# Transformer stack with gated convolution, three attentions, state-space scan and MLPs

A Trainium2 kernel in raw Bass, and a series of changes to it. Each change is traced through the code, then its result is given.

The kernel builds one instruction queue per engine in Python; `P.emit`, where it signals, and `P.dma` return a (semaphore, count) token, and `P.wait` puts a wait into a queue when that count is not yet known there. Weights stream in chunks through `RAW` (4 slots) and are split into a high part on ACT and a low part on DVE in `WH` and `WL` (4 slots); `gemm` multiplies them with a split activation in three PE products accumulated in the PSUM pairs of `G`. An evacuation function is called after the last K tile of each `gemm`, and small steps queued in `bg` are emitted between the weight halves. Four further PSUM banks `TB` are handed out by `bank` and returned with the token of their last reader. `phase` makes ACT, DVE and Pool wait for the engines' counts before buffers of a closed section are reused.

## The inputs

The reference program's inputs, by name, type and shape:

~~~text
x: float32 [1, 256, 2048]
even_norm: float32 [1, 2048]
even_w_in: float32 [1, 2048, 7168]
even_b_glu: float32 [1, 2048]
even_w_dw: float32 [1, 31, 1024]
even_b_dw: float32 [1, 1024]
even_conv_ln_g: float32 [1, 1024]
even_conv_ln_b: float32 [1, 1024]
even_w_pw: float32 [1, 1024, 1024]
even_b_pw: float32 [1, 1024]
even_w_out: float32 [1, 2048, 2048]
odd_norm: float32 [1, 2048]
odd_w_in: float32 [1, 2048, 2896]
odd_q_norm: float32 [1, 512]
odd_w_qb: float32 [1, 512, 2048]
odd_kv_norm: float32 [1, 256]
odd_w_uk: float32 [1, 16, 128, 256]
odd_w_uv: float32 [1, 16, 256, 128]
odd_w_iq: float32 [1, 512, 1024]
odd_ik_ln_g: float32 [1, 64]
odd_ik_ln_b: float32 [1, 64]
odd_w_out: float32 [1, 2048, 2048]
final_norm: float32 [2048]
norm_mix_2: float32 [2, 2048]
norm_mlp_2: float32 [2, 2048]
norm_final_2: float32 [2048]
a_w_in_2: float32 [1, 2048, 6144]
a_lambda_2: float32 [1, 4, 128]
a_subln_2: float32 [1, 256]
a_w_out_2: float32 [1, 2048, 2048]
b_a_re_2: float32 [1, 128, 64]
b_a_im_2: float32 [1, 128, 64]
b_log_dt_2: float32 [1, 128]
b_b_re_2: float32 [1, 128, 64, 16]
b_b_im_2: float32 [1, 128, 64, 16]
b_c_re_2: float32 [1, 128, 16, 64]
b_c_im_2: float32 [1, 128, 16, 64]
b_d_2: float32 [1, 2048]
b_w_glu_2: float32 [1, 2048, 4096]
c_w_in_2: float32 [0, 2048, 12288]
c_w_out_2: float32 [0, 4096, 2048]
mlp_w1_2: float32 [2, 2048, 8192]
mlp_w2_2: float32 [2, 8192, 2048]
~~~

## The kernel

This version passes the check below. Parts that the changes do not touch are left out, as marked.

~~~python
from collections import deque
from contextlib import ExitStack
import math
import numpy as np
import concourse.bass as bass
from concourse import mybir
ALU = mybir.AluOpType
ACT = mybir.ActivationFunctionType
AX = mybir.AxisListType
F32 = mybir.dt.float32
F32R = mybir.dt.float32r
I32 = mybir.dt.int32
EPS = 1e-6
NEG = -3.0e38
NR = 4
RS = 4
D = 2048
KTOP = 64
COLS = {}
_n = 0
for _name, _w in (("even_norm", 16), ("b_glu", 16), ("w_dw", 248), ("b_dw", 8), ("ln_g", 8), ("ln_b", 8),
                  ("b_pw", 8), ("odd_norm", 16), ("q_norm", 4), ("ik_g", 1), ("ik_b", 1), ("norm_mix", 32),
# ... lines 23 to 26 left out
NCOLS = _n
CONST = {"ident": (0, 128), "ones": (128, 128), "causal": (256, 384), "chunk": (640, 384), "iota": (1024, 256),
         "even": (1280, 1), "odd": (1281, 1)}
NCONST = 1282
class Prog:
    ENG = ("pe", "act", "dve", "pool", "sp")
# ... lines 33 to 36 left out
    def wait(self, e, waits):
        need = {}
        stack = [waits]
        while stack:
            w = stack.pop()
            if w is None:
                continue
            if isinstance(w, tuple) and len(w) == 2 and isinstance(w[0], str):
                need[w[0]] = max(need.get(w[0], 0), w[1])
            else:
                stack.extend(w)
        for s, v in need.items():
            if self.seen[e].get(s, 0) < v:
                self.seen[e][s] = v
                self.q[e].append(("wait", s, v))
    def emit(self, e, waits, fn, sig=True):
        self.wait(e, waits)
        self.q[e].append(("op", fn, e if sig else None, 1))
# ... lines 55 to 57 left out
        return None
    def dma(self, e, waits, out, in_, sem):
        self.wait(e, waits)
        self.q[e].append(("op", lambda g: g.dma_start(out, in_), sem, 16))
        self.count[sem] = self.count.get(sem, 0) + 16
        return (sem, self.count[sem])
    def now(self, *engines):
        return [(e, self.count[e]) for e in engines if self.count.get(e, 0)]
# ... lines 66 to 73 left out
def build_program(nc, t):
    P = Prog()
    top = ExitStack()
    def sb(name, shape, dt=F32, ctx=top):
        return ctx.enter_context(nc.sbuf_tensor(name, shape, dt))
    RAW = sb("RAW", [128, NR, 2048])
    WH = sb("WH", [128, RS, 1024], F32R)
    WL = sb("WL", [128, RS, 1024], F32R)
    X = sb("X", [128, 2, D])
    A1h = sb("A1h", [128, 16, 256], F32R)
    A1l = sb("A1l", [128, 16, 256], F32R)
    CV = sb("CV", [128, NCOLS])
    CID = sb("CID", [128, 256])
    ST = sb("ST", [128, 64])
    NS = sb("NS", [128, 64])
    DG = sb("DG", [128, 256])
    RB = sb("RB", [128, 256])
    G = [top.enter_context(nc.psum_tensor(f"G{i}", [128, 512], F32)) for i in range(4)]
    TB = [top.enter_context(nc.psum_tensor(f"T{i}", [128, 512], F32)) for i in range(4)]
    IDENT = CID[:, 0:128]
    ONES = CID[:, 128:256]
    def col(name, i=0, n=1):
        return CV[:, COLS[name] + i:COLS[name] + i + n]
    def act(out, in_, func, waits, scale=1.0, bias=0.0, accum=None):
        if accum is None:
            return P.emit("act", waits, lambda g: g.activation(out, in_, func, scale=scale, bias=bias))
        return P.emit("act", waits, lambda g: g.activation(out, in_, func, scale=scale, bias=bias, accum_out=accum))
    def tt(out, a, b, op, waits, e="dve"):
        return P.emit(e, waits, lambda g: g.tensor_tensor(out, a, b, op))
    def ts(out, a, s1, s2, op0, op1=None, waits=(), e="dve"):
        if op1 is None:
            return P.emit(e, waits, lambda g: g.tensor_scalar(out, a, s1, None, op0))
        return P.emit(e, waits, lambda g: g.tensor_scalar(out, a, s1, s2, op0, op1))
    def stt(out, a, s, b, op0, op1, waits):
        return P.emit("dve", waits, lambda g: g.scalar_tensor_tensor(out=out, in0=a, scalar=s, in1=b, op0=op0, op1=op1))
# ... lines 109 to 112 left out
    def rmax(out, a, waits, negate=False):
        return P.emit("dve", waits, lambda g: g.tensor_reduce(out, a, AX.X, ALU.max, negate=negate))
    def mm(out, lhsT, rhs, start, stop, waits=(), sig=False):
        return P.emit("pe", waits, lambda g: g.matmul(out, lhsT, rhs, start=start, stop=stop, skip_group_check=True), sig)
    def tr(out, in_, waits=(), sig=False):
        return P.emit("pe", waits, lambda g: g.transpose(out, in_, IDENT), sig)
    def split(hi, lo, src, waits, bank=True):
        a = act(hi, src, ACT.Copy, waits)
        return tt(lo, src, hi.bitcast(F32), ALU.subtract, [a, waits])
    bank_free = [None] * 4
    bank_live = [False] * 4
    bank_next = [0]
    def bank():
        i = bank_next[0] % 4
        bank_next[0] += 1
        assert not bank_live[i]
        bank_live[i] = True
        return i, TB[i], bank_free[i]
    def release(i, tok):
        bank_live[i] = False
        bank_free[i] = tok
    chunks = []
    def stream_gemm(tag, w, K, n0, N, first=0):
        kts = K // 128
        v = w.rearrange("(k p) n -> p k n", p=128)
# ... lines 138 to 142 left out
    C = {"val": 0, "gt": 1024, "ag": 2048, "q": 3072, "k": 4096, "v": 5120, "bg": 6144}
# ... lines 144 to 199 left out
    def issue_dmas(n=len(chunks)):
        while state["dma"] < n:
            c = state["dma"]
            if c >= NR and freed[c - NR] is None:
                return
            arrive[c] = P.dma("sp", freed[c - NR] if c >= NR else None, raw_view(c), chunks[c][1], f"w{c % NR}")
            state["dma"] += 1
    def split_next():
        n = state["split"]
        if n >= len(halves):
            return False
        c, h = halves[n]
        if arrive[c] is None or (n >= RS and half_read[n - RS] is None):
            return False
        N = chunks[c][2][1]
        src = RAW[:, c % NR, h * 2 * N:(h + 1) * 2 * N]
        hi, lo = WH[:, n % RS, 0:2 * N], WL[:, n % RS, 0:2 * N]
        old = half_read[n - RS] if n >= RS else None
        a = act(hi, src, ACT.Copy, [arrive[c], old])
        d = tt(lo, src, hi.bitcast(F32), ALU.subtract, [a, arrive[c], old])
        half_ready[n] = d
        state["split"] += 1
        if h == 1:
            freed[c] = [d]
            issue_dmas()
        return True
    def pump_stream():
        while split_next():
            pass
    soon = deque()
    bg = deque()
    def pump_bg(n):
        for _ in range(min(n, len(bg))):
            bg.popleft()()
    def flush_bg():
        pump_bg(len(bg))
    pair_free = [[None, None], [None, None]]
    pair_next = [0]
    def gemm(tag, Ah, Al, kts, fm, evac, ready, steps=0, kready=None, first=0):
        pp = pair_next[0] % 2
        pair_next[0] += 1
        B = G[2 * pp:2 * pp + 2]
        last = [None, None]
        P.wait("pe", ready)
        P.wait("pe", pair_free[pp])
        seen = 0
        for k0 in [(first + k) % kts for k in range(0, kts, 4)]:
            c = state["chunk"]
            assert chunks[c][0] == tag, (chunks[c][0], tag)
            N = chunks[c][2][1]
            for h in range(2):
                pump_stream()
                n = half_at[(c, h)]
                assert half_ready[n] is not None
                P.wait("pe", half_ready[n])
                for j in range(2):
                    kt = k0 + 2 * h + j
                    begin = seen == 0
                    seen += 1
                    if kready is not None:
                        P.wait("pe", kready(kt))
                    hi = WH[:, n % RS, j * N:(j + 1) * N]
                    lo = WL[:, n % RS, j * N:(j + 1) * N]
                    end = seen == kts
                    if fm:
                        for s in range(4):
                            o = B[s // 2][:, 256 * (s % 2):256 * (s % 2) + 256]
                            ws = slice(128 * s, 128 * s + 128)
                            mm(o, hi[:, ws], Ah[:, kt, :], begin and s % 2 == 0, False)
                            mm(o, hi[:, ws], Al[:, kt, :], False, False)
                            last[s // 2] = mm(o, lo[:, ws], Ah[:, kt, :], False, end,
                                              sig=s == 3 or (end and s % 2 == 1))
                    else:
                        for i in range(2):
                            o = B[i][:, 0:N]
                            tk = slice(128 * i, 128 * i + 128)
                            mm(o, Ah[:, kt, tk], hi, begin, False)
                            mm(o, Ah[:, kt, tk], lo, False, False)
                            last[i] = mm(o, Al[:, kt, tk], hi, False, end, sig=i == 1 or end)
                half_read[n] = last[1]
                if soon and seen > 2:
                    soon.popleft()()
                pump_bg(steps)
            state["chunk"] += 1
        for i in range(2):
            o = B[i][:, :].rearrange("p (a b) -> p a b", b=256) if fm else B[i][:, 0:N]
            pair_free[pp][i] = evac(o, i, last[i])
# ... lines 287 to 295 left out
    def phase():
        assert not bg
        pump_stream()
        tok = P.now("pe", "act", "dve", "pool")
        for e in ("act", "dve", "pool"):
            P.wait(e, tok)
        return tok
# ... lines 303 to 315 left out
    def transpose_scaled(src, kts, g, evac, waits):
        toks = []
        for k in range(0, kts, 2):
            n = min(2, kts - k)
            b, T, free = bank()
            for j in range(n):
                for i in range(2):
                    tok = tr(T[:, 256 * j + 128 * i:256 * j + 128 * i + 128], src[:, i, (k + j) * 128:(k + j) * 128 + 128],
                             [free, waits], sig=(j == n - 1 and i == 1))
            r = evac(k, T[:, 0:256 * n].rearrange("p (a b) -> p a b", b=256), n, tok)
            release(b, r)
            toks.append(r)
        return toks
    def to_A(Ah, Al, g, off=0):
        def ev(k, ap, n, tok):
            a = [act(Ah[:, off + k + j, :], ap[:, j, :], ACT.Copy, [tok], scale=g(k + j)) for j in range(n)]
            for j in range(n):
                d = stt(Al[:, off + k + j, :], ap[:, j, :], g(k + j), Ah[:, off + k + j, :].bitcast(F32),
                        ALU.mult, ALU.subtract, [a[-1], tok])
            return d
        return ev
    x_tok = [{}, {}]
    nrm = {"n": 0}
    def x_done():
        return [v for d_ in x_tok for v in d_.values()]
    def norm_steps(blk, ev, old=None):
        n0 = 512 * blk
        w = [x_tok[0][n0], x_tok[1][n0]]
        def squares():
            for i in range(2):
                b, T, free = bank()
                r = act(T[:, 0:512], X[:, i, n0:n0 + 512], ACT.Square, [w, free, old],
                        accum=NS[:, 4 * i + blk:4 * i + blk + 1])
                release(b, r)
                nrm["sq", i, blk] = r
        def turn(k):
            def run():
                b, T, free = bank()
                for j in range(2):
                    for i in range(2):
                        c = 128 * (4 * blk + k + j)
                        tok = tr(T[:, 256 * j + 128 * i:256 * j + 128 * i + 128], X[:, i, c:c + 128], [free, w],
                                 sig=j == 1 and i == 1)
                r = ev(4 * blk + k, T[:, 0:512].rearrange("p (a b) -> p a b", b=256), 2, tok)
                release(b, r)
                for j in range(2):
                    nrm["k", 4 * blk + k + j] = r
            return run
        return [squares] + ([turn(0), turn(2)] if ev is not None else [])
    def row_scales(cols_tok, rcol):
        b, T, free = bank()
        r = None
        for i in range(2):
            r = ts(DG[:, 128 * i:128 * i + 128], IDENT, rcol[:, i:i + 1], None, ALU.mult, waits=[cols_tok, nrm.get("dg")])
        for i in range(2):
            tk = mm(T[:, 128 * i:128 * i + 128], ONES, DG[:, 128 * i:128 * i + 128], True, True, [free, r], sig=i == 1)
        nrm["dg"] = tk
        r = vcopy(RB[:, :], T[:, 0:256], [tk])
        release(b, r)
        return r
    def norm_finish(rows=True, waits=()):
        sq = [nrm["sq", i, k] for i in range(2) for k in range(4)]
        S_ = NS[:, 0:8].rearrange("p (a b) -> p a b", b=4)
        r = P.emit("dve", [sq, waits], lambda g: g.tensor_reduce(NS[:, 8:10], S_, AX.X, ALU.add))
        r = ts(NS[:, 8:10], NS[:, 8:10], 1.0 / D, EPS, ALU.mult, ALU.add, [r])
        r = rsqrt_col(NS[:, 12:14], NS[:, 8:10], NS[:, 10:12], [r])
        r = tt(NS[:, 14:16], NS[:, 12:14], NS[:, 12:14], ALU.mult, [r])
        nrm["r"] = r
        if rows:
            rows_soon()
        return r
    def rows_soon():
        def run():
            nrm["rb"] = row_scales(nrm["r"], NS[:, 12:14])
        soon.append(run)
    RC = [NS[:, 12:13], NS[:, 13:14]]
    R2 = [NS[:, 14:15], NS[:, 15:16]]
    RB2 = RB[:, :].unsqueeze(1).to_broadcast([128, 2, 256])
    def kA(kt):
        return nrm["k", kt]
    def accumulate(n0, ev=None, scale=None, last=True, old=None):
        def run(ap, i, tok):
            xs = X[:, i, n0:n0 + 512]
            if scale is None:
                r = tt(xs, xs, ap, ALU.add, [tok, x_tok[i].get(n0)])
            else:
                r = stt(xs, ap, scale[i], xs, ALU.mult, ALU.add, [tok, x_tok[i].get(n0), nrm["r"]])
            x_tok[i][n0] = r
            if last and i == 1:
                bg.extend(norm_steps(n0 // 512, ev, old))
            return r
        return run
    def softmax(S, p, mask, scale, st, tok, extra=()):
        a = stt(p, S[:, 0:384], scale, mask, ALU.mult, ALU.add, [tok, extra])
        free = a
        m = [rmax(ST[:, st + i:st + i + 1], p[:, (0, 128)[i]:(128, 384)[i]], [a], negate=True) for i in range(2)]
        for i in range(2):
            v = p[:, (0, 128)[i]:(128, 384)[i]]
            e = act(v, v, ACT.Exp, [m[i]], bias=ST[:, st + i:st + i + 1], accum=ST[:, st + 2 + i:st + 3 + i])
        r = recip(ST[:, st + 4:st + 6], ST[:, st + 2:st + 4], [e])
        for i in range(2):
            v = p[:, (0, 128)[i]:(128, 384)[i]]
            d = ts(v, v, ST[:, st + 4 + i:st + 5 + i], None, ALU.mult, waits=[r])
        return free, d
    def transpose_p(p, tok):
        b, T, free = bank()
        tr(T[:, 0:128], p[:, 0:128], [free, tok])
        tr(T[:, 128:256], p[:, 128:256])
        tk = tr(T[:, 256:384], p[:, 256:384], sig=True)
        return b, T, tk
    c0 = P.dma("pool", None, CV[:, :], t["cols"], "m_cv")
    c1 = P.dma("pool", None, CID[:, :], t["consts"][:, 0:256], "m_id")
    xv = t["x"][0].rearrange("(i p) n -> p i n", p=128)
    for k in range(4):
        r = P.dma("sp", None, X[:, :, 512 * k:512 * k + 512], xv[:, :, 512 * k:512 * k + 512], f"m_x{k}")
        x_tok[0][512 * k] = x_tok[1][512 * k] = [r, c1]
        if k == 1:
            issue_dmas(1)
    issue_dmas()
    pump_stream()
    P.wait("act", c0)
    P.wait("dve", c0)
    for k in range(4):
        bg.extend(norm_steps(k, to_A(A1h, A1l, lambda k_: col("even_norm", k_)), c1))
    flush_bg()
    norm_finish()
    ph = phase()
    ctx = ExitStack()
    A2h = sb("A2h_e", [128, 16, 256], F32R, ctx)
    A2l = sb("A2l_e", [128, 16, 256], F32R, ctx)
    MK = sb("MK_e", [128, 384], ctx=ctx)
    U = sb("U", [128, 8, 286], ctx=ctx)
    Y = sb("Y", [128, 8, 256], ctx=ctx)
    BG = sb("BG", [128, 8, 256], ctx=ctx)
    SC = sb("SC_e", [128, 4, 384], ctx=ctx)
    ctxq = ExitStack()
    QT = sb("QT", [128, 8, 256], ctx=ctxq)
    KT = sb("KT", [128, 8, 256], ctx=ctxq)
    V = sb("V", [128, 2, 1024], ctx=ctxq)
    SG = SC[:, :, :].rearrange("p a b -> p (a b)")[:, 0:1024].rearrange("p (a b) -> p a b", b=256)
    mk = P.dma("pool", ph, MK[:, :], t["consts"][:, 256:640], "m_mk")
    z = P.emit("pool", None, lambda g: g.memset(U[:, :, 0:30], 0.0))
    sg_read = [None] * 2
    u_tok = [None] * 8
    def ev_gt(nb):
        def ev(ap, i, tok):
            g = SG[:, 2 * i:2 * i + 2, :]
            r = tt(g, ap, RB2, ALU.mult, [tok, sg_read[i], nrm["rb"]])
            for j in range(2):
                s = 2 * i + j
                sg_tok[i] = act(SG[:, s, :], SG[:, s, :], ACT.Sigmoid, [r], bias=col("b_glu", 8 + 4 * nb + s))
            return r
        return ev
    def ev_val(nb):
        def ev(ap, i, tok):
            c = 4 * nb + 2 * i
            f = tt(U[:, c:c + 2, 30:286], ap, RB2, ALU.mult, [tok, nrm["rb"]])
            for j in range(2):
                r = stt(U[:, c + j, 30:286], U[:, c + j, 30:286], col("b_glu", c + j), SG[:, 2 * i + j, :],
                        ALU.add, ALU.mult, [f, sg_tok[i]])
                u_tok[c + j] = r
            sg_read[i] = r
            return f
        return ev
    sg_tok = [None] * 2
    y_tok = [None] * 8
    def conv_step(j, c4):
        def run():
            for c in range(c4, c4 + 4):
                w = col("w_dw", 31 * c + j)
                if j == 0:
                    y_tok[c] = ts(Y[:, c, :], U[:, c, 0:256], w, col("b_dw", c), ALU.mult, ALU.add, [u_tok[c], z])
                else:
                    y_tok[c] = stt(Y[:, c, :], U[:, c, j:j + 256], w, Y[:, c, :], ALU.mult, ALU.add, [y_tok[c], z])
        return run
    for nb in range(2):
        gemm(f"gt{nb}", A1h, A1l, 16, True, ev_gt(nb), None, nb, kready=kA)
        gemm(f"val{nb}", A1h, A1l, 16, True, ev_val(nb), None, nb)
        bg.extend(conv_step(j, 4 * nb) for j in range(31))
    def ev_fm(dst, c0_, func=None, out_tok=None, waits=None, rows=True):
        def ev(ap, i, tok):
            o = dst[:, c0_ + 2 * i:c0_ + 2 * i + 2, :]
            r = tt(o, ap, RB2, ALU.mult, [tok, waits, nrm["rb"]]) if rows else act(o, ap, ACT.Copy, [tok, waits])
            f = act(o, o, func, [r]) if func is not None else r
            if out_tok is not None:
                out_tok.append(f)
            return r
        return ev
    def ev_tm(dst, n0, N=512, out_tok=None):
        def ev(ap, i, tok):
            r = act(dst[:, i, n0:n0 + N], ap[:, 0:N], ACT.Copy, [tok, nrm["r"]], scale=RC[i])
            if out_tok is not None:
                out_tok.append(r)
            return r
        return ev
    qkv = []
    for i in range(2):
        gemm(f"q{i}", A1h, A1l, 16, True, ev_fm(QT, 4 * i, out_tok=qkv), None, 1)
        gemm(f"k{i}", A1h, A1l, 16, True, ev_fm(KT, 4 * i, out_tok=qkv), None, 1)
        gemm(f"v{i}", A1h, A1l, 16, False, ev_tm(V, 512 * i, out_tok=qkv), None, 1)
    bgt = []
    gemm("bg0", A1h, A1l, 16, True, ev_fm(BG, 0, ACT.Silu, bgt), None, 1)
    sc_free = [None] * 4
    yb = []
    def moba(h):
# ... lines 521 to 523 left out
        def scores():
# ... lines 525 to 527 left out
            f, s["p"] = softmax(T, p, MK[:, :], 128.0 ** -0.5, 8 + 8 * n, tk, [mk, sc_free[n], sg_read])
            release(b, f)
        def turn():
            b, T, tk = transpose_p(p, s["p"])
            sc_free[n] = tk
            s["pT"] = act(pT, T[:, 0:384], ACT.Copy, [tk, sc_free[2 + n], sg_read])
            release(b, s["pT"])
        def pv():
            b, T, free = bank()
            mm(T[:, 0:256], V[:, 0, 128 * h:128 * h + 128], pT[:, 0:256], True, False, [free, s["pT"]])
            tk = mm(T[:, 128:256], V[:, 1, 128 * h:128 * h + 128], pT[:, 256:384], False, True, sig=True)
            sc_free[2 + n] = tk
            g = tt(BG[:, h, :], T[:, 0:256], BG[:, h, :], ALU.mult, [tk, bgt])
            release(b, g)
            yb.append(split(A2h[:, 8 + h, :], A2l[:, 8 + h, :], BG[:, h, :], [g]))
        return [scores, turn, pv]
    ms = [moba(h) for h in range(8)]
    for h in range(9):
        if h < 8:
            bg.append(ms[h][0])
        if h > 0:
            bg.append(ms[h - 1][1])
            bg.append(ms[h - 1][2])
    gemm("bg1", A1h, A1l, 16, True, ev_fm(BG, 4, ACT.Silu, bgt), None, 1)
    GA = U[:, :, 0:256]
    ga = []
    def ev_ga(nb):
        def ev(ap, i, tok):
            o = GA[:, 4 * nb + 2 * i:4 * nb + 2 * i + 2, :]
            r = tt(o, ap, RB2, ALU.mult, [tok, y_tok])
            ga.append(act(o, o, ACT.Silu, [r]))
            return r
        return ev
    LN = SC[:, :, :].rearrange("p a b -> p (a b)")
    MU, VAR, RSD = LN[:, 0:256], LN[:, 256:512], LN[:, 512:768]
    ln = {}
    def ln_sum(src, w):
        b, T, free = bank()
        for c in range(8):
            tk = mm(T[:, 0:256], ONES, src[:, c, :], c == 0, c == 7, [free, w], sig=c == 7)
        return b, T, tk
    def ln_mean():
        b, T, tk = ln_sum(Y, y_tok)
        ln["mu"] = ts(MU, T[:, 0:256], 1.0 / 1024, None, ALU.mult, waits=[tk, yb, sc_free])
        release(b, ln["mu"])
    def ln_center(c):
        def run():
            d = tt(Y[:, c:c + 4, :], Y[:, c:c + 4, :], MU.unsqueeze(1).to_broadcast([128, 4, 256]), ALU.subtract, ln["mu"])
            ln["q", c] = act(BG[:, c:c + 4, :], Y[:, c:c + 4, :], ACT.Square, [d, yb])
# ... lines 577 to 582 left out
    def ln_out(c):
        def run():
            d = tt(Y[:, c:c + 4, :], Y[:, c:c + 4, :], RSD.unsqueeze(1).to_broadcast([128, 4, 256]), ALU.mult, ln["r"])
            for k in range(c, c + 4):
                ln["y", k] = act(Y[:, k, :], Y[:, k, :], ACT.Silu, [d], scale=col("ln_g", k), bias=col("ln_b", k))
# ... lines 588 to 595 left out
    def ln_split(c):
        def run():
            for k in (c, c + 2):
                pwin[k // 2] = split(PWh[:, k:k + 2, :], PWl[:, k:k + 2, :], Y[:, k:k + 2, :],
                                     [ln["y", k], ln["y", k + 1], heads_done])
# ... lines 601 to 604 left out
    ya = []
    def ev_pw(nb):
        def ev(ap, i, tok):
            for j in range(2):
                c = 4 * nb + 2 * i + j
                r = stt(GA[:, c, :], ap[:, j, :], col("b_pw", c), GA[:, c, :], ALU.add, ALU.mult, [tok, ga])
            c = 4 * nb + 2 * i
            ya.append(split(A2h[:, c:c + 2, :], A2l[:, c:c + 2, :], GA[:, c:c + 2, :], [r]))
            return r
# ... lines 614 to 628 left out
    CKV = sb("CKV", [128, 2, 256], ctx=ctx)
    CKT = sb("CKT", [128, 2, 256], ctx=ctx)
    GT = sb("GT", [128, 16, 256], ctx=ctx)
    QT = sb("QT_o", [128, 16, 256], ctx=ctx)
    MM = sb("MM", [128, 384], ctx=ctx)
    MK = sb("MK_o", [128, 384], ctx=ctx)
    KG = sb("KG", [128, 256], ctx=ctx)
    Z = sb("Z", [128, 4416], ctx=ctx)
# ... lines 637 to 646 left out
    CQ = zv(2, 512)
    IK = zv(2, 128)
    IKT = zv(256)
    IQ = zv(8, 256)
    IW = zv(2, 16)
    SCR = zv(384)
    RL = zv(2, 128)
# ... lines 654 to 715 left out
    def index_head(h):
        def run():
            b, T, free = bank()
            r0 = 64 * (h % 2)
            l = IQ[r0:r0 + 64, h // 2, :]
            k = IKT[r0:r0 + 64, :]
            mm(T[:, 0:128], l[:, 0:128], k[:, 0:128], True, True, [free, iqt, ckr["ik"]])
            tk = mm(T[:, 128:384], l[:, 128:256], k, True, True, sig=True)
            rr = ts(T[:, 0:384], T[:, 0:384], 0.0, None, ALU.max, waits=[tk])
            r = stt(SCR[:, 0:128], T[:, 0:128], IW[:, 0, h:h + 1], SCR[:, 0:128], ALU.mult, ALU.add, [rr, sc_tok[0]])
            r = stt(SCR[:, 128:384], T[:, 128:384], IW[:, 1, h:h + 1], SCR[:, 128:384], ALU.mult, ALU.add,
                    [rr, sc_tok[0]])
            sc_tok[0] = r
            release(b, r)
        return run
    topk = {}
    def top_rows(i, w):
        c0_, c1_ = ((0, 128), (128, 384))[i]
        S = SCR[:, c0_:c1_]
        W = IQ[:, 2 * i:2 * i + 2, :].rearrange("p a b -> p (a b)")
        wk, eq = W[:, 0:c1_ - c0_], W[:, 256:256 + c1_ - c0_]
        M8 = ST[:, 32 + 8 * i:40 + 8 * i]
        cn = ST[:, 48 + 2 * i:49 + 2 * i]
        def run():
            src, r = S, [sc_tok[0], iq_dead]
            for n in range(KTOP // 8):
                r = P.emit("dve", r, lambda g, s_=src: g.max(M8, s_))
                if n < KTOP // 8 - 1:
                    r = P.emit("dve", r, lambda g, s_=src: g.match_replace(wk, M8, s_, NEG))
                    src = wk
            v = M8[:, 7:8]
            a = ts(wk, S, v, None, ALU.is_gt, waits=[r])
            r1 = P.emit("dve", [a], lambda g: g.tensor_reduce(cn, wk, AX.X, ALU.add))
            b_ = ts(eq, S, v, None, ALU.is_equal, waits=[r1])
            m = MM[:, c0_:c1_]
            sc = P.emit("dve", [b_], lambda g: g.tensor_tensor_scan(m, eq, eq, cn, ALU.bypass, ALU.add))
            topk[i] = (wk, eq, m, c0_, c1_, sc)
        return run
    def top_rows2(i):
        def run():
            wk, eq, m, c0_, c1_, sc = topk[i]
            r = stt(m, m, float(KTOP) + 0.5, eq, ALU.is_lt, ALU.mult, [sc])
            r = tt(m, m, wk, ALU.max, [r])
            r = ts(m, m, -NEG, NEG, ALU.mult, ALU.add, [r])
            topk[i] = tt(m, m, MK[:, c0_:c1_], ALU.min, [r])
# ... lines 761 to 772 left out
    QL = [zv(2, 256) for _ in range(2)]
    PP = [zv(384) for _ in range(2)]
    PT = [zv(384) for _ in range(2)]
    OL = [zv(2, 256) for _ in range(2)]
# ... lines 777 to 779 left out
    def dsa(h):
# ... lines 781 to 821 left out
        def out():
            c, w, ar = chunk_uv[h // 8]
            b, T, free = bank()
            mm(T[:, 0:256], w[:, 2 * (h % 8), :], OL[n][:, 0, :], True, False, [free, ar, s["ol"]])
            tk = mm(T[:, 0:256], w[:, 2 * (h % 8) + 1, :], OL[n][:, 1, :], False, True, sig=True)
            fr["ol", n] = tk
            if h % 8 == 7:
                free_raw(c, tk)
            g = tt(GT[:, h, :], T[:, 0:256], GT[:, h, :], ALU.mult, [tk, gts])
            release(b, g)
            oo.append(split(A2h[:, h, :], A2l[:, h, :], GT[:, h, :], [g]))
        return [scores, soft, turn, pv, out]
    ds = [dsa(h) for h in range(16)]
# ... lines 835 to 837 left out
            if 0 <= h < 16:
                ds[h][k]()
    GP = NS[:, 32:48]
    gp = tt(GP, col("final", 0, 16), col("norm_mix", 0, 16), ALU.mult, None)
    ev_dif = to_A(A1h, A1l, lambda k: GP[:, k:k + 1])
    P.wait("act", gp)
    P.wait("dve", gp)
    a1_free = P.now("pe")
    for i in range(4):
        gemm(f"oo{i}", A2h, A2l, 16, False, accumulate(512 * i, ev_dif, old=[a1_free, gp]), [oo], 1)
    flush_bg()
    r = norm_finish(rows=False)
    ctx.close()
    ph = phase()
    ctx = ExitStack()
    A2h = sb("A2h_a", [128, 16, 256], F32R, ctx)
    A2l = sb("A2l_a", [128, 16, 256], F32R, ctx)
    MK = sb("MK_a", [128, 384], ctx=ctx)
    Qb = [sb(f"Qa{i}", [128, 4, 256], ctx=ctx) for i in range(2)]
    Kb = [sb(f"Ka{i}", [128, 4, 256], ctx=ctx) for i in range(2)]
    Vb = [sb(f"Va{i}", [128, 2, 512], ctx=ctx) for i in range(2)]
    PA = [sb(f"PA{i}", [128, 2, 384], ctx=ctx) for i in range(2)]
    PTa = [sb(f"PTa{i}", [128, 384], ctx=ctx) for i in range(2)]
    OA = [sb(f"OA{i}", [128, 2, 256], ctx=ctx) for i in range(2)]
    JK = sb("JK", [128, 2, 256], ctx=ctx)
    GR = sb("GR", [128, D], ctx=ctx)
    ld = P.dma("act", ph, GR[:, :], t["final_row"], "m_row")
    r1 = vcopy(NS[:, 18:20], NS[:, 12:14], nrm["r"])
    turned = P.now("pe")
    def rescale(k):
        def run():
            for i in range(2):
                xs = X[:, i, 512 * k:512 * k + 512]
                x_tok[i][512 * k] = stt(xs, xs, NS[:, 18 + i:19 + i], GR[:, 512 * k:512 * k + 512], ALU.mult, ALU.mult,
                                        [r1, ld, x_tok[i][512 * k], turned])
            norm_steps(k, None, None)[0]()
        return run
    def rescaled():
        r = norm_finish(rows=False)
        nrm["r"] = tt(NS[:, 12:14], NS[:, 12:14], NS[:, 18:20], ALU.mult, [r])
    def rescaled_rows():
        nrm["rb"] = row_scales(nrm["r"], NS[:, 12:14])
    bg.extend([rescale(k) for k in range(4)] + [rescaled, rescaled_rows])
    mk = P.dma("pool", ph, MK[:, :], t["consts"][:, 640:1024], "m_mk")
    L = ST[:, 48:56]
    r = tt(L[:, 0:1], col("lam", 0), col("lam", 1), ALU.mult, None)
    r = tt(L[:, 1:2], col("lam", 2), col("lam", 3), ALU.mult, [r])
    b, T, free = bank()
    tk = mm(T[:, 0:2], ONES, L[:, 0:2], True, True, [free, r], sig=True)
    r = act(L[:, 2:4], T[:, 0:2], ACT.Exp, [tk])
    release(b, r)
    lambda_init = 0.8 - 0.6 * math.exp(-0.3 * 0)
    r = tt(L[:, 4:5], L[:, 3:4], L[:, 2:3], ALU.subtract, [r])
    lam = ts(L[:, 5:6], L[:, 4:5], -lambda_init, None, ALU.add, waits=[r])
    SUBG = ST[:, 56:58]
    sgt = ts(SUBG, col("subln", 0, 2), 1.0 - lambda_init, None, ALU.mult)
    fr = {}
    oo = []
    def diff(h, ready, done):
        n = h % 2
        s = {}
        Q_, K_, V_ = Qb[(h // 2) % 2], Kb[(h // 2) % 2], Vb[(h // 2) % 2]
        def scores(u):
            def run():
                b, T, free = bank()
                c = 2 * (h % 2) + u
                mm(T[:, 0:128], Q_[:, c, 0:128], K_[:, c, 0:128], True, True, [free, ready])
                tk = mm(T[:, 128:384], Q_[:, c, 128:256], K_[:, c, :], True, True, sig=True)
                f, s["p", u] = softmax(T, PA[n][:, u, :], MK[:, :], 128.0 ** -0.5, 8 + 8 * u, tk,
                                       [mk, fr.get(("p", n)), fr.get(("st", u))])
                fr["st", u] = s["p", u]
                release(b, f)
            return run
        def turn():
            d = stt(PA[n][:, 0, :], PA[n][:, 1, :], L[:, 5:6], PA[n][:, 0, :], ALU.mult, ALU.add,
                    [s["p", 0], s["p", 1], lam])
            b, T, tk = transpose_p(PA[n][:, 0, :], d)
            fr["p", n] = tk
            s["pT"] = act(PTa[n][:, :], T[:, 0:384], ACT.Copy, [tk, fr.get(("pT", n))])
            release(b, s["pT"])
        def pv():
            b, T, free = bank()
            pT = PTa[n]
            v0, v1 = (V_[:, i, 256 * (h % 2):256 * (h % 2) + 256] for i in range(2))
            mm(T[:, 0:256], pT[:, 0:128], v0, True, False, [free, s["pT"]])
            mm(T[:, 256:512], pT[:, 128:256], v0, False, False)
            tk = mm(T[:, 256:512], pT[:, 256:384], v1, False, True, sig=True)
            fr["pT", n] = tk
            done.append(tk)
            r = act(OA[n][:, :, :], T[:, :].rearrange("p (a b) -> p a b", b=256), ACT.Copy, [tk, fr.get(("o", n))])
            release(b, r)
            r = rms_stats(OA[n], JK, 256, [r, fr.get("rms")], s=24)
            for i in range(2):
                r = ts(OA[n][:, i, :], OA[n][:, i, :], ST[:, 28 + i:29 + i], None, ALU.mult, waits=[r])
            fr["rms"] = r
            s["o"] = r
        def out():
            tk = transpose_scaled(OA[n], 2, None, to_A(A2h, A2l, lambda k: SUBG[:, k:k + 1], off=2 * h), [s["o"], sgt])
            fr["o", n] = tk
            kt_tok[h] = tk
        return [scores(0), scores(1), turn, pv, out]
    done = [[], []]
    kt_tok = {}
    for i in range(4):
        rd = []
        w = done[i % 2]
        done[i % 2] = []
        Vd, Qd, Kd = Vb[i % 2], Qb[i % 2], Kb[i % 2]
        def ev_v(ap, k, tok):
            r = act(Vd[:, k, :], ap, ACT.Copy, [tok, w, nrm["r"]], scale=RC[k])
            rd.append(r)
            return r
        gemm(f"aq{i}", A1h, A1l, 16, True, ev_fm(Qd, 0, out_tok=rd, waits=w), None, 1, kready=kA)
        gemm(f"ak{i}", A1h, A1l, 16, True, ev_fm(Kd, 0, out_tok=rd, waits=w), None, 1)
        flush_bg()
        heads = [diff(h, rd, done[i % 2]) for h in (2 * i, 2 * i + 1)]
        bg.extend(st for hd in heads for st in hd[0:2])
        gemm(f"av{i}", A1h, A1l, 16, False, ev_v, None, 1)
        flush_bg()
        bg.extend(hd[k] for k in (2, 3, 4) for hd in heads)
    a1_free = P.now("pe")
    ev_mlp = to_A(A1h, A1l, lambda k: col("norm_mlp", k))
    for i in range(4):
        gemm(f"ao{i}", A2h, A2l, 16, False, accumulate(512 * i, ev_mlp, old=a1_free), None, 1,
             kready=lambda kt: kt_tok[kt // 2])
    flush_bg()
    norm_finish(rows=False)
    ctx.close()
    def mlp(l, Ah, Al, next_ev, ctx, side=()):
        bg.extend(side)
        Bh = [sb(f"Bh{l}{i}", [128, 8, 256], F32R, ctx) for i in range(2)]
        Bl = [sb(f"Bl{l}{i}", [128, 8, 256], F32R, ctx) for i in range(2)]
        RE = [sb(f"RE{l}{i}", [128, 512], ctx=ctx) for i in range(2)]
        SQ = [sb(f"SQ{l}{i}", [128, 512], ctx=ctx) for i in range(2)]
# ... lines 972 to 975 left out
        def ev_up(s, nb):
            def ev(ap, i, tok):
                n = n_ev[0] % 2
                n_ev[0] += 1
                R, S = (v[n][:, :].rearrange("p (a b) -> p a b", b=256) for v in (RE, SQ))
                a = act(R, ap, ACT.Relu, [tok, re_read[n]])
                d = stt(S, ap, 0.0, R, ALU.max, ALU.mult, [a, sq_read[n]])
                re_read[n] = d
                k = 4 * nb + 2 * i
                x_ = split(Bh[s % 2][:, k:k + 2, :], Bl[s % 2][:, k:k + 2, :], S, [d, b_read[s % 2]])
                sq_read[n] = x_
                ready[s % 2].append(x_)
                return d
# ... lines 989 to 1005 left out
    MAGIC = 12582912.0
    ctxs = ExitStack()
    BD = [sb(f"BD{i}", [128, 64, 32], ctx=ctxs) for i in range(2)]
    CD = [sb(f"CD{i}", [128, 16, 128], ctx=ctxs) for i in range(2)]
    IO = sb("IO", [128, 258], ctx=ctxs)
    MAG = sb("MAG", [128, 64], ctx=ctxs)
    FQ = sb("FQ", [128, 64], ctx=ctxs)
    HT = sb("HT", [128, 16, 256], ctx=ctxs)
    ph = phase()
    HF = HT[:, :, :].rearrange("p a b -> p (a b)")
    BR = [HF[:, 1024 * i:1024 * i + 1024] for i in range(2)]
    T1, T2 = (HF[:, 2048 + 512 * i:2560 + 512 * i].rearrange("p (a b) -> p a b", b=16) for i in range(2))
    aw = [HF[:, 3072 + 64 * i:3136 + 64 * i] for i in range(12)]
    WI = HF[:, 3840:3904].bitcast(I32)
# ... lines 1020 to 1045 left out
    def s5_params():
        LR, LI = col("a_re", 0, 64), col("a_im", 0, 64)
# ... lines 1048 to 1115 left out
    CS = [sb(f"CS{i}", [128, 256], ctx=ctx) for i in range(4)]
    SN = [sb(f"SN{i}", [128, 256], ctx=ctx) for i in range(4)]
    TW = [sb(f"TW{i}", [128, 2, 256], ctx=ctx) for i in range(2)]
    WW = [sb(f"WW{i}", [128, 2, 256], ctx=ctx) for i in range(2)]
    ZZ = [sb(f"ZZ{i}", [128, 2, 256], ctx=ctx) for i in range(2)]
    XX = [sb(f"XX{i}", [128, 4, 256], ctx=ctx) for i in range(2)]
    LB = [sb(f"LB{i}", [128, 5, 128], ctx=ctx) for i in range(2)]
    GG = [sb(f"GG{i}", [128, 256], ctx=ctx) for i in range(2)]
    HPI = NS[:, 20:21]
# ... lines 1125 to 1144 left out
    def prep(ct):
# ... lines 1146 to 1150 left out
        L_ = LB[ct % 2]
        act(L_[:, 0:4, :], T[:, :].rearrange("p (a b) -> p a b", b=128), ACT.Copy, [tk, rd.get(("lb", ct % 2))])
        r = act(L_[:, 4, :], T[:, 256:384], ACT.Copy, [tk], scale=-1.0)
        release(b, r)
        rd["lbt", ct] = r
        if ct % 2 == 0:
            h = HT[:, ct:ct + 2, :]
            ht[ct] = ht[ct + 1] = tt(h, h, RB2, ALU.mult, [nrm["rb"], nrm["k", ct], nrm["k", ct + 1]])
    def drive(m):
        ct, j = m // 4, m % 4
        b, T, free = bank()
        ps = slice(32 * j, 32 * j + 32)
        for i in range(2):
            tk = mm(T[:, 256 * i:256 * i + 256], LB[ct % 2][ps, i, :], HT[ps, ct, :], True, True,
                    [free, rd["lbt", ct], ht[ct]], i == 1)
        return b, T, tk
    def rot(v, m):
        return v[m % 4][:, :].unsqueeze(1).to_broadcast([128, 2, 256])
    def drive_turned(m, bu):
        n = m % 2
        b, T, tk = bu
        B = T[:, :].rearrange("p (a b) -> p a b", b=256)
        r1 = tt(WW[n][:, :, :], B, rot(CS, m), ALU.mult, [tk, tab[m]])
        r2 = tt(ZZ[n][:, :, :], B, rot(SN, m), ALU.mult, [tk, rd.get(("xz", n))])
        release(b, r2)
        s5["p", m] = [r1, r2]
    def drive_sum(m):
        n = m % 2
        W, Zz = WW[n], ZZ[n]
        r6 = tt(W[:, 1, :], W[:, 1, :], Zz[:, 0, :], ALU.subtract, s5["p", m])
        r5 = tt(W[:, 0, :], W[:, 0, :], Zz[:, 1, :], ALU.add, s5["p", m])
        s5["w", m] = [r5, r6]
    def scans(m):
        n = m % 2
        mg = MAG[:, m:m + 1].to_broadcast([128, 256])
        for i in range(2):
            s5["z", m] = P.emit("dve", s5["w", m], lambda g, i=i: g.tensor_tensor_scan(
                ZZ[n][:, i, :], mg, WW[n][:, i, :], 0.0, ALU.mult, ALU.add))
    def turn_back(m):
        n = m % 2
        t1 = tt(XX[n][:, 0:2, :], ZZ[n][:, :, :], rot(CS, m), ALU.mult, [s5["z", m], rd.get(("xx", n))])
        t2 = tt(XX[n][:, 2:4, :], ZZ[n][:, :, :], rot(SN, m), ALU.mult, [s5["z", m]])
        rd["cs", m % 4] = rd["xz", n] = t2
        return t2
    def readout(m, xt):
        ct, j = m // 4, m % 4
        o = G[ct % 2][32 * j:32 * j + 32, 0:256]
        cs = slice(32 * j, 32 * j + 32)
        X_ = XX[m % 2]
        for n, (l, x_) in enumerate(((2, 0), (3, 1), (4, 3), (3, 2))):
            tk = mm(o, LB[ct % 2][:, l, cs], X_[:, x_, :], n == 0, n == 3, [rd.get(("y", ct % 2)), xt] if n == 0 else None,
                    n == 3)
        rd["xx", m % 2] = tk
        return tk
    gready = {}
    def finish_sum(ct, tk):
        n = ct % 2
        r = stt(GG[n][:, :], HT[:, ct, :], col("b_d", ct), G[n][:, 0:256], ALU.mult, ALU.add, [tk, rd.get(("gg", n))])
        rd["y", n] = r
        a = act(GG[n][:, :], GG[n][:, :], ACT.Gelu_apprx_tanh, [r])
        s5["g", ct] = act(A1h[:, ct, :], GG[n][:, :], ACT.Copy, [a])
    def finish_split(ct):
        n = ct % 2
        x_ = tt(A1l[:, ct, :], GG[n][:, :], A1h[:, ct, :].bitcast(F32), ALU.subtract, [s5["g", ct]])
        rd["gg", n] = x_
        gready[ct] = x_
    for m in range(3):
# ... lines 1218 to 1261 left out
    VL = [sb(f"VL{i}", [128, 512], ctx=ctx) for i in range(2)]
    SGt = [sb(f"SGt{i}", [128, 512], ctx=ctx) for i in range(2)]
    GR = sb("GR2", [128, D], ctx=ctx)
# ... lines 1265 to 1269 left out
    def ev_l(ap, i, tok):
        vt[i] = act(VL[i][:, :], ap, ACT.Copy, [tok, vr[i]])
        return vt[i]
    def ev_g(n0):
        def ev(ap, i, tok):
            a = act(SGt[i][:, :], ap, ACT.Sigmoid, [tok, vr[i]])
            d = tt(VL[i][:, :], VL[i][:, :], SGt[i][:, :], ALU.mult, [a, vt[i]])
            xs = X[:, i, n0:n0 + 512]
            r = tt(xs, xs, VL[i][:, :], ALU.add, [d, x_tok[i].get(n0)])
            x_tok[i][n0] = r
            vr[i] = r
            if i == 1:
                bg.extend(norm_steps(n0 // 512, ev_m1))
            return a
# ... lines 1284 to 1301 left out
    for e in P.ENG:
        for item in P.q[e]:
            used.add(item[1] if item[0] == "wait" else item[2])
    used.discard(None)
    sems = {s: top.enter_context(nc.semaphore(f"s_{s}")) for s in sorted(used)}
    block = top.enter_context(nc.Block())
    @block.sync
    def _(eng):
        P.play("sp", eng, sems)
# ... lines 1311 to 1337 left out
def kernel(**inputs):
# ... lines 1339 to 1346 left out
    cols = _np.concatenate([
# ... lines 1348 to 1351 left out
        _np.tile(a["odd_ik_ln_g"].reshape(-1), 2).reshape(128, 1), _np.tile(a["odd_ik_ln_b"].reshape(-1), 2).reshape(128, 1),
# ... lines 1353 to 1369 left out
    t = {n: nc.dram_tensor(f"in_{n}", v.shape, _mybir.dt.from_np(v.dtype), kind="ExternalInput").ap()
         for n, v in arrays.items()}
    t["out"] = nc.dram_tensor("out_0", (1, 256, 2048), _mybir.dt.from_np(_np.dtype("float32")), kind="ExternalOutput").ap()
# ... lines 1373 to 1376 left out
~~~

## The check

Each version is built for the chip and then run in the instruction-level simulator with its race detector on. The run must end, and the outputs must be finite and agree with the reference within bounds. A version can fail by a data race (a PSUM bank conflict among them), a semaphore race, a deadlock, NaN or inf, wrong values, a read of memory that it has not written, or a refusal by the build. The simulator fills memory that was never written with NaN and refuses most reads of bytes that still belong to an earlier tile.

## Change 1, to the kernel above

~~~diff
--- before.py
+++ after.py
@@ -844,7 +844,8 @@
     P.wait("dve", gp)
     a1_free = P.now("pe")
     for i in range(4):
-        gemm(f"oo{i}", A2h, A2l, 16, False, accumulate(512 * i, ev_dif, old=[a1_free, gp]), [oo], 1)
+        gemm(f"oo{i}", A2h, A2l, 16, False, accumulate(512 * i, ev_dif, old=[a1_free, gp]), None, 1 if i else 2,
+             kready=lambda kt: oo[kt])
     flush_bg()
     r = norm_finish(rows=False)
     ctx.close()
@@ -877,18 +878,21 @@
         nrm["r"] = tt(NS[:, 12:14], NS[:, 12:14], NS[:, 18:20], ALU.mult, [r])
     def rescaled_rows():
         nrm["rb"] = row_scales(nrm["r"], NS[:, 12:14])
-    bg.extend([rescale(k) for k in range(4)] + [rescaled, rescaled_rows])
     mk = P.dma("pool", ph, MK[:, :], t["consts"][:, 640:1024], "m_mk")
     L = ST[:, 48:56]
-    r = tt(L[:, 0:1], col("lam", 0), col("lam", 1), ALU.mult, None)
-    r = tt(L[:, 1:2], col("lam", 2), col("lam", 3), ALU.mult, [r])
-    b, T, free = bank()
-    tk = mm(T[:, 0:2], ONES, L[:, 0:2], True, True, [free, r], sig=True)
-    r = act(L[:, 2:4], T[:, 0:2], ACT.Exp, [tk])
-    release(b, r)
+    lam = []
+    def lam_dots():
+        r = tt(L[:, 0:1], col("lam", 0), col("lam", 1), ALU.mult, ph)
+        lam.append(tt(L[:, 1:2], col("lam", 2), col("lam", 3), ALU.mult, [r]))
+    def lam_exps():
+        b, T, free = bank()
+        tk = mm(T[:, 0:2], ONES, L[:, 0:2], True, True, [free, lam[0]], sig=True)
+        r = act(L[:, 2:4], T[:, 0:2], ACT.Exp, [tk])
+        release(b, r)
+        r = tt(L[:, 4:5], L[:, 3:4], L[:, 2:3], ALU.subtract, [r])
+        lam.append(ts(L[:, 5:6], L[:, 4:5], -lambda_init, None, ALU.add, waits=[r]))
     lambda_init = 0.8 - 0.6 * math.exp(-0.3 * 0)
-    r = tt(L[:, 4:5], L[:, 3:4], L[:, 2:3], ALU.subtract, [r])
-    lam = ts(L[:, 5:6], L[:, 4:5], -lambda_init, None, ALU.add, waits=[r])
+    bg.extend([lam_dots, lambda: None] + [rescale(k) for k in range(4)] + [rescaled, rescaled_rows, lam_exps])
     SUBG = ST[:, 56:58]
     sgt = ts(SUBG, col("subln", 0, 2), 1.0 - lambda_init, None, ALU.mult)
     fr = {}
~~~

The change makes the `oo` gemms wait for `oo[kt]` per K tile instead of for all of `oo`, and moves the lambda computation into `bg` steps around the rescaling. Two things are to be checked: whether `oo[kt]` covers the writes of slice `kt` of `A2h` and `A2l`, and whether `rescaled_rows` sets `nrm["rb"]` before `aq0`'s `ev_fm` reads it.

`out` of head `h` ends in `oo.append(split(A2h[:, h, :], A2l[:, h, :], GT[:, h, :], [g]))`. `split` writes the high part on ACT, and its vector subtraction, which writes the low part, waits for that ACT token; the vector token returned covers both writes. The loop around `ds[h][k]()` takes stage 4 of heads 0 to 15 in turn, one append each, so entry `kt` belongs to slice `kt`, and 16 entries exist when `oo0` is built. `gemm` runs `P.wait("pe", kready(kt))` ahead of the matmuls that read slice `kt`. Every slice is complete before PE reads it.

`aq0` has 4 chunks of 2 halves and drains one step per half, eight in all. `phase` asserted an empty `bg`, which now holds nine: `lam_dots`, an empty step, four `rescale` steps, `rescaled`, `rescaled_rows`, `lam_exps`. The eighth is `rescaled_rows`, and `ev_fm` is called after the chunk loop, so it finds the new `nrm["rb"]`. `lam_exps` follows in the first half of `ak0`, before any `turn`, which waits for both tokens in `lam`.

Verdict: it passes the check.

Result: the version passed the check.

## Change 2, on top of change 1

~~~diff
--- before.py
+++ after.py
@@ -844,8 +844,7 @@
     P.wait("dve", gp)
     a1_free = P.now("pe")
     for i in range(4):
-        gemm(f"oo{i}", A2h, A2l, 16, False, accumulate(512 * i, ev_dif, old=[a1_free, gp]), None, 1 if i else 2,
-             kready=lambda kt: oo[kt])
+        gemm(f"oo{i}", A2h, A2l, 16, False, accumulate(512 * i, ev_dif, old=[a1_free, gp]), [oo], 1)
     flush_bg()
     r = norm_finish(rows=False)
     ctx.close()
@@ -871,8 +870,7 @@
                 xs = X[:, i, 512 * k:512 * k + 512]
                 x_tok[i][512 * k] = stt(xs, xs, NS[:, 18 + i:19 + i], GR[:, 512 * k:512 * k + 512], ALU.mult, ALU.mult,
                                         [r1, ld, x_tok[i][512 * k], turned])
-            norm_steps(k, None, None)[0]()
-        return run
+        return run, lambda: norm_steps(k, None, None)[0]()
     def rescaled():
         r = norm_finish(rows=False)
         nrm["r"] = tt(NS[:, 12:14], NS[:, 12:14], NS[:, 18:20], ALU.mult, [r])
@@ -892,7 +890,10 @@
         r = tt(L[:, 4:5], L[:, 3:4], L[:, 2:3], ALU.subtract, [r])
         lam.append(ts(L[:, 5:6], L[:, 4:5], -lambda_init, None, ALU.add, waits=[r]))
     lambda_init = 0.8 - 0.6 * math.exp(-0.3 * 0)
-    bg.extend([lam_dots, lambda: None] + [rescale(k) for k in range(4)] + [rescaled, rescaled_rows, lam_exps])
+    rs = [rescale(k) for k in range(4)]
+    no = lambda: None
+    bg.extend([lam_dots, no, rs[0][0], no] + [f for k in range(3) for f in (rs[k][1], rs[k + 1][0])]
+              + [rs[3][1], lam_exps, rescaled, no, rescaled_rows])
     SUBG = ST[:, 56:58]
     sgt = ts(SUBG, col("subln", 0, 2), 1.0 - lambda_init, None, ALU.mult)
     fr = {}
@@ -951,7 +952,7 @@
             r = act(Vd[:, k, :], ap, ACT.Copy, [tok, w, nrm["r"]], scale=RC[k])
             rd.append(r)
             return r
-        gemm(f"aq{i}", A1h, A1l, 16, True, ev_fm(Qd, 0, out_tok=rd, waits=w), None, 1, kready=kA)
+        gemm(f"aq{i}", A1h, A1l, 16, True, ev_fm(Qd, 0, out_tok=rd, waits=w), None, 1 if i else 2, kready=kA)
         gemm(f"ak{i}", A1h, A1l, 16, True, ev_fm(Kd, 0, out_tok=rd, waits=w), None, 1)
         flush_bg()
         heads = [diff(h, rd, done[i % 2]) for h in (2 * i, 2 * i + 1)]
~~~

The change restores the single `[oo]` wait, splits each `rescale` step into a scaling part and a squares part, reorders `bg` with empty steps, and drains two steps per half in `aq0`. Two things are to be checked: whether each squares part waits on the `x_tok` its own scaling part set, and whether `rescaled_rows` sets `nrm["rb"]` before `aq0`'s `ev_fm` reads it.

`run` of `rescale(k)` stores the tokens of its two scalings in `x_tok[0][512 * k]` and `x_tok[1][512 * k]`. The second function returned calls `norm_steps(k, None, None)` only when it is itself run, and `norm_steps` then takes `w = [x_tok[0][n0], x_tok[1][n0]]`, for which `squares` makes ACT wait. In `bg` the scaling parts stand at positions 3, 6, 8 and 10, and the squares parts at 5, 7, 9 and 11. Each squares part therefore finds the tokens of its own scaling.

The list has 15 entries: four at the front, six from the comprehension, five at the end. `aq0` drains two per half over eight halves, 16 slots, so all 15 are emitted inside its chunk loop. `rescaled` at 13 comes after the last squares part and sets `nrm["r"]`; `rescaled_rows` at 15 waits for it and sets `nrm["rb"]`. `ev_fm` is called after the loop and reads that token. `lam_exps` at 12 follows `lam_dots` at 1, so `lam[0]` exists. The `[oo]` wait covers all 16 slices before the first matmul of `oo0`.

Verdict: it passes the check.

Result: the version passed the check.

## Change 3, to the kernel above

~~~diff
--- before.py
+++ after.py
@@ -548,7 +548,7 @@
         if h > 0:
             bg.append(ms[h - 1][1])
             bg.append(ms[h - 1][2])
-    gemm("bg1", A1h, A1l, 16, True, ev_fm(BG, 4, ACT.Silu, bgt), None, 1)
+    gemm("bg1", A1h, A1l, 16, True, ev_fm(BG, 4, ACT.Silu, bgt), None, 2)
     GA = U[:, :, 0:256]
     ga = []
     def ev_ga(nb):
@@ -1190,7 +1190,7 @@
         n = m % 2
         t1 = tt(XX[n][:, 0:2, :], ZZ[n][:, :, :], rot(CS, m), ALU.mult, [s5["z", m], rd.get(("xx", n))])
         t2 = tt(XX[n][:, 2:4, :], ZZ[n][:, :, :], rot(SN, m), ALU.mult, [s5["z", m]])
-        rd["cs", m % 4] = rd["xz", n] = t2
+        rd["cs", m % 4] = t2
         return t2
     def readout(m, xt):
         ct, j = m // 4, m % 4
~~~

The change drains two `bg` steps per half during the `bg1` gemm instead of one, and stops storing `t2` under `rd["xz", n]` in `turn_back`. Two things are to be checked: whether `r2` in `drive_turned` overwrites `ZZ[n]` only after `turn_back`'s reads are known complete, and whether every `pv` reading `BG[:, h, :]` is emitted after the `ev_fm` that writes it.

`r2` in `drive_turned` still asks for `rd.get(("xz", n))`, but `turn_back` now stores only `rd["cs", m % 4]`. The lookup returns `None`, which `P.wait` skips, so `r2` waits for `tk` alone and its order behind `t2` is lost. This fault lies in the state-space section, far behind the even block in the queues.

The 62 `conv_step` entries leave `bg` before `bg0`: 16 in `gt1` and `val1`, the other 46 in the 48 slots of the six `q`, `k`, `v` gemms. The 24 `moba` steps then stand alone, and `bg1` drains two in each of 8 halves, 16 in all. Their order is scores 0, then scores h, turn h-1, pv h-1; position 16 is `pv` of head 4. Its product reads `BG[:, 4, :]` and waits for `[tk, bgt]`, where `bgt` holds only the two tokens of `bg0`, which wrote slices 0 to 3. Slices 4 to 7 are written by `ev_fm(BG, 4, ACT.Silu, bgt)`, called after the chunk loop, behind that product on the same vector queue. The product reads memory never written, and it is met first.

Verdict: it reads memory that it has not written, or goes out of bounds.

Result: the version read memory that it had not written, or went out of bounds.

~~~text
RuntimeError: Attempt to read data for sbuf tensor BG (id: 23) accessed memory that's uninitialized
~~~

## Change 4, to the kernel above

~~~diff
--- before.py
+++ after.py
@@ -423,8 +423,8 @@
         tr(T[:, 128:256], p[:, 128:256])
         tk = tr(T[:, 256:384], p[:, 256:384], sig=True)
         return b, T, tk
-    c0 = P.dma("pool", None, CV[:, :], t["cols"], "m_cv")
-    c1 = P.dma("pool", None, CID[:, :], t["consts"][:, 0:256], "m_id")
+    c1 = P.dma("act", None, CID[:, :], t["consts"][:, 0:256], "m_id")
+    c0 = P.dma("act", None, CV[:, :], t["cols"], "m_cv")
     xv = t["x"][0].rearrange("(i p) n -> p i n", p=128)
     for k in range(4):
         r = P.dma("sp", None, X[:, :, 512 * k:512 * k + 512], xv[:, :, 512 * k:512 * k + 512], f"m_x{k}")
@@ -432,12 +432,13 @@
         if k == 1:
             issue_dmas(1)
     issue_dmas()
-    pump_stream()
     P.wait("act", c0)
     P.wait("dve", c0)
     for k in range(4):
         bg.extend(norm_steps(k, to_A(A1h, A1l, lambda k_: col("even_norm", k_)), c1))
-    flush_bg()
+        flush_bg()
+        if k > 0:
+            split_next()
     norm_finish()
     ph = phase()
     ctx = ExitStack()
~~~

The change loads `CID` and then `CV` from the `act` queue, and replaces the opening `pump_stream` with a `flush_bg` per norm block and a `split_next` after each block but the first. Two things are to be checked: whether every first reader of `CID` and `CV` is ordered after `c1` or `c0`, and whether each weight half is split before a `gemm` reads its `WH` and `WL` slots.

`c1` and `c0` count on separate semaphores, `m_id` and `m_cv`, one transfer of 16 each. Every `x_tok` entry is `[r, c1]`, so the transposes reading `IDENT` make PE wait for `c1` through `[free, w]`. The first vector read of `IDENT` is in `row_scales`; by then the vector queue has waited, in `to_A`, for transposes that followed `c1`. `CV` is first read as the scale in `to_A`, and `P.wait("act", c0)` and `P.wait("dve", c0)` stand before the loop. The ACT queue issues both transfers ahead of its own wait, so no circle arises. All first readers are ordered.

`issue_dmas()` issues the first `NR` = 4 chunks, so `arrive` is set when `split_next` runs after blocks 1, 2 and 3 and splits halves 0, 1 and 2. `phase` calls `pump_stream`, which splits half 3 and stops at half 4, because `n >= RS` and `half_read[0]` is `None`. `gemm` calls `pump_stream` again ahead of every half, asserts `half_ready[n]` and makes PE wait for it. Each half is split before its slot is read.

Verdict: it passes the check.

Result: the version passed the check.
